# A change to a kernel

A Trainium2 kernel in raw Bass. Each change is traced through the code before it is run; then its result is given, and at the end why.

## The inputs

From the reference program:

~~~python
D_MODEL = 1024
BATCH = 1
SEQ = 256
DEPTH = 1
DEC_BATCH = 8
DEC_SEQ = 8
PAST_LEN = 2048
PAGE_SIZE = 128
SSD_D_INNER = D_MODEL
SSD_HEADDIM = 64
SSD_HEADS = SSD_D_INNER // SSD_HEADDIM
SSD_GROUPS = 2
SSD_STATE = 128
SSD_CONV = 4
SSD_CHUNK = 128
SSD_CONV_DIM = SSD_D_INNER + 2 * SSD_GROUPS * SSD_STATE
S5_WIDTH = D_MODEL
S5_GROUP = 16
S5_GROUPS = S5_WIDTH // S5_GROUP
S5_STATE = 64
IN_PROJ_SPLITS = (
    SSD_D_INNER,
    SSD_D_INNER + SSD_CONV_DIM,
    SSD_D_INNER + SSD_CONV_DIM + SSD_HEADS,
    SSD_D_INNER + SSD_CONV_DIM + SSD_HEADS + S5_WIDTH,
    SSD_D_INNER + SSD_CONV_DIM + SSD_HEADS + S5_WIDTH + D_MODEL,
)
IN_PROJ_DIM = SSD_D_INNER + SSD_CONV_DIM + SSD_HEADS + S5_WIDTH + 2 * D_MODEL
MEM_LEN = 256
MEM_HEADS = 4
MEM_HEAD_DIM = D_MODEL // MEM_HEADS
MOE_GROUPS = 4
MOE_EXPERTS_PER_GROUP = 8
MOE_TOP_K = 2
MOE_D_FF = D_MODEL // 2
NORM_EPS = 1e-6
kernel_name = 'hybrid_ssd_s5_memxattn_hmoe_step'
~~~

The reference program's inputs, by name, type and shape:

~~~text
x_prompt: float32 [1, 256, 1024]
x_sample: float32 [8, 8, 1024]
state_conv: float32 [1, 8, 3, 1536]
state_ssd: float32 [1, 8, 16, 64, 128]
state_s5_re: float32 [1, 8, 64, 64]
state_s5_im: float32 [1, 8, 64, 64]
cache_mem_k: float32 [1, 8, 256, 4, 256]
cache_mem_v: float32 [1, 8, 256, 4, 256]
mem_prompt: float32 [1, 256, 1024]
norm_mix_g: float32 [1, 1024]
w_in: float32 [1, 1024, 5648]
conv_w: float32 [1, 4, 1536]
conv_b: float32 [1, 1536]
ssd_dt_bias: float32 [1, 16]
ssd_a_log: float32 [1, 16]
ssd_d: float32 [1, 16]
ssd_norm_g: float32 [1, 1024]
w_ssd_branch: float32 [1, 1024, 1024]
s5_lambda_re: float32 [1, 64, 64]
s5_lambda_im: float32 [1, 64, 64]
s5_log_step: float32 [1, 64]
s5_b_re: float32 [1, 64, 64, 16]
s5_b_im: float32 [1, 64, 64, 16]
s5_c_re: float32 [1, 64, 16, 64]
s5_c_im: float32 [1, 64, 16, 64]
s5_d: float32 [1, 1024]
w_glu: float32 [1, 1024, 2048]
b_glu: float32 [1, 2048]
w_mix_out: float32 [1, 1024, 1024]
norm_mem_q_g: float32 [1, 1024]
norm_mem_kv_g: float32 [1, 1024]
w_mem_q: float32 [1, 1024, 1024]
w_mem_k: float32 [1, 1024, 1024]
w_mem_v: float32 [1, 1024, 1024]
w_mem_o: float32 [1, 1024, 1024]
norm_ffn_g: float32 [1, 1024]
w_router_group: float32 [1, 1024, 4]
b_router_group: float32 [1, 4]
w_router_expert: float32 [1, 1024, 32]
b_router_expert: float32 [1, 32]
w_exp_gate: float32 [1, 4, 8, 1024, 512]
w_exp_up: float32 [1, 4, 8, 1024, 512]
w_exp_down: float32 [1, 4, 8, 512, 1024]
norm_final_g: float32 [1024]
~~~

## The kernel

This version passes the check below. Parts that the changes do not touch are left out, as marked.

~~~python
from contextlib import ExitStack
import concourse.bass as bass
from concourse import mybir
F32 = mybir.dt.float32
F32R = mybir.dt.float32r
I32 = mybir.dt.int32
ACT = mybir.ActivationFunctionType
ALU = mybir.AluOpType
AX = mybir.AxisListType
P = 128
D = 1024
KT = D // P
NP, NS = 256, 64
T = NP + NS
NB, LS = 8, 8
ROWS = (128, 128, 64)
NC = 3
CD = 1536
CT = CD // P
HEADS, HD = 16, 64
STATE = 128
S5G, S5K, S5N = 64, 16, 64
NST = S5G * S5N // P
MEM, MH, MD = 256, 4, 256
NG, NE, TOPF = 4, 8, 512
EPS = 1e-6
TWO_PI = 6.283185307179586
PI = 3.1415925
BLK = 512
CH = 2048
RAW = 6
PAIR = 4
CHUNKS = [(x, part, half) for x, part in ((0, 0), (0, 1), (1, 0), (1, 1), (0, 2), (1, 2)) for half in range(2)]
NCH = len(CHUNKS)
GCH = NCH * NE // 2
CD0, LO0 = 8, RAW
RING = 6
STAT_SLOTS = 3
COL = {"z": 0, "xbc": D, "dt": D + CD, "u5": D + CD + HEADS, "ga": D + CD + HEADS + D, "gb": D + CD + HEADS + 2 * D}
V_MIX, V_SSD, V_Q, V_KV, V_FFN, V_D5, V_GLU, V_CW, V_CB = 0, 8, 16, 24, 32, 40, 48, 64, 112
BLOCKS = (
# ... lines 42 to 54 left out
BIDX = {b[0]: n for n, b in enumerate(BLOCKS)}
FILL = (
# ... lines 57 to 60 left out
LATE = {24: ["ko00", "ko01"], 25: ["ko10", "ko11"], 26: ["dtT"], 27: ["dt3"], 29: ["cs"]}
def plan():
# ... lines 63 to 66 left out
    j += [f"u5{m}" for m in range(KT)]
    j += [f"bt{q}" for q in range(4)] + [f"ct{q}" for q in range(4)]
    for st in range(NST):
        j += [f"bu{st}r", f"bu{st}i"]
# ... lines 71 to 75 left out
    for c in range(NC):
        j += [f"tr{c}0", f"tr{c}1", f"tb{c}", f"cb{c}"]
    j += ["s00", "s01"]
    j += [f"csb0{c}" for c in range(NC)] + ["h00a", "h00b"]
# ... lines 80 to 98 left out
    for b in range(NB):
        j += [f"kt{b}{i}" for i in range(4)] + [f"sp{b}", f"ot{b}"]
    j += [f"o{n}{c}" for n in range(2) for c in range(NC)]
    j += [f"ft{c}{h}" for c in range(NC) for h in range(2)]
    j += ["lg", "rk"]
    return j
PLAN = plan()
RB = 6
BANK = {job: (n % RB, n // RB) for n, job in enumerate(PLAN)}
assert len(BANK) == len(PLAN)
LAST = {}
for _n, _k in (("u5", KT), ("xbc", CT), ("mk", KT), ("z", KT), ("ga", KT), ("sb", KT), ("gb", KT), ("q", KT)):
    for _i in range(_k // 4):
        LAST[f"{_n}{_i}"] = f"{_n}{4 * _i + 3}"
for _i in range(2):
    LAST[f"mv{_i}"] = f"mv{2 * _i + 1}"
    LAST[f"gv{_i}"], LAST[f"gg{_i}"] = f"gv{4 * _i + 3}", f"gg{4 * _i + 3}"
    LAST[f"mx{_i}"], LAST[f"o{_i}"] = f"mx{_i}{NC - 1}", f"o{_i}{NC - 1}"
SEMS = (
    "ld_par ld_x ld_mem ld_small ld_s5 ld_st0 ld_st1 ld_st2 ld_st3 ld_kv0 ld_kv1 ld_h ld_fin "
    "dve act pool consts rows ss var rs0 xn s5w s5c s5par bx cx inj "
    "tab_ready tab_used scan s5rot sl y5_full y5_free convout xc "
    "dtx sp_e dt_ready cs_in wdec etot bblk csd csm mt y_done ysq yr yn glu_used "
    "hn2 nmax pexp sb_full ob_full osb zeroed rt_a rt_e rt_oh npass "
    "fin_y pg gx_full gx_free xhi xlo chunk_done hi lo sil hh t_full hthi htlo y_free sc_full sc_free rgdec fin fy "
    "out_v out_k out_s5 out_cv out_st0 out_st1 out_st2 out_st3 out_hl out_y0 out_y1 out_y2"
).split()
def layer(nc, a, o):
    ctx = ExitStack()
    with ctx:
        def sb(name, shape, dt=F32):
            return ctx.enter_context(nc.sbuf_tensor(name, shape, dt))
        def sem(name):
            return ctx.enter_context(nc.semaphore(name))
        ring_at = (nc.sbuf_base + 31) // 32 * 32
        ring = sb("ring", [P, RING * 4096])
        work_at = (nc.sbuf_base + 31) // 32 * 32
        work = sb("work", [P, 23500])
        def rounded(name, at, cols):
            return nc.alloc_sbuf_tensor_at(name, [P, cols], F32R, offset=at)
        wsplit = rounded("wsplit", ring_at, PAIR * 2 * CH)
        xsplit = rounded("xsplit", work_at + 4 * 9984, 2 * D)
        hsplit = rounded("hsplit", work_at + 4 * 14080, 4 * TOPF)
        slots = [ring[:, 4096 * i:4096 * (i + 1)] for i in range(RING)]
        def w(at, *dims):
            n = 1
            for d in dims:
                n *= d
            v = work[:, at:at + n]
            return view(v, dims)
        def r(at, *dims):
            n = 1
            for d in dims:
                n *= d
            at += STAT_SLOTS * 4096
            return view(ring[:, at:at + n], dims)
        def view(v, dims):
            names = "abcd"[:len(dims)]
            if len(dims) == 1:
                return v
            kw = {names[i]: dims[i] for i in range(len(dims) - 1)}
            return v.rearrange(f"p ({' '.join(names)}) -> p {' '.join(names)}", **kw)
# ... lines 161 to 163 left out
        before = sb("before", [P, P])
        upto_s = sb("upto_s", [NS, NB, LS])
        same_s = sb("same_s", [NS, NB, LS])
        neg = sb("neg", [P, P])
        neg_s = sb("neg_s", [NS, NB, LS])
        iota = sb("iota", [P, P])
        half2 = sb("half2", [P, 2])
# ... lines 171 to 194 left out
        psum = [ctx.enter_context(nc.psum_tensor(f"bank{i}", [P, 512], F32)) for i in range(8)]
# ... lines 196 to 200 left out
        def bank(job):
            return psum[BANK[job][0]]
        def got(eng, job):
            b, turn = BANK[job]
            eng.wait_ge(full[b], turn + 1)
        def done(eng, job):
            b, turn = BANK[job]
            eng.wait_ge(free[b], turn + 1)
        def emptied(ins, job):
            ins.then_inc(free[BANK[job][0]], 1)
# ... lines 211 to 217 left out
        st_nat = w(7168, 2, 2, P)
        cv_nat = w(7680, CD)
        memraw = w(9216, 2, D)
        junk = w(11264, D)
        lamrow = w(12288, 3, P)
        vecrow = w(12672, P)
        ddrow = w(12800, P)
        lsrow = w(12928, 2)
        dd8 = w(12930, 2)
        xcT = w(9216, CT, T)
        mnT = w(13056, KT, MEM)
        bnat = w(15104, 2, NST, S5K)
        bx = w(16128, 2, NST, 2, S5K)
        cnat = w(18176, 2, KT, S5N)
        cx = w(19200, 2, KT, 2, S5N)
        tmp512 = w(21248, 512)
        inj = w(22784, 2, NB, NST)
        h0s = w(21760, 2, NB, NST)
        tab = [r(2560 * i, 2, 4, T) for i in range(2)]
        bT = r(5120, KT, 2, P)
        cT = r(7168, KT, 2, P)
        tabtmp = r(9216, 2, 4, P)
        cvin = [r(10240 + 347 * i, 347) for i in range(2)]
        cvout = [r(10934 + 344 * i, 344) for i in range(2)]
        sl = r(11622, 2, 9 * NST)
        ub = [w(15104 + 640 * i, 2, T) for i in range(2)]
        m1 = w(16384, 2, T)
        m2 = w(17024, 2, T)
        wb = [w(17664 + 640 * i, 2, T) for i in range(2)]
        n1 = w(18944, 2, T)
        n2 = w(19584, 2, T)
        sbuf = [w(20224 + 640 * i, 2, T) for i in range(3)]
        rm = [w(22144 + 320 * i, T) for i in range(2)]
        kout = w(13056, 2, D)
        s5out = w(15104, 6, P)
        ncout = w(16128, CD)
        xdt = r(0, NC, D)
        wx = r(3072, NC, D)
        bblk = r(6144, 2, NB, P)
        hbuf = [r(8192, NB, P), r(10240, NB, P), w(15616, NB, P), w(16640, NB, P)]
        h0T = r(9216, NB, P)
        s0T = r(11264, D)
        hl = r(8192, D)
# ... lines 261 to 264 left out
        cbT = w(19968, NC, 2, P)
        dm = [[w(20736 + 1280 * i, 4, P), w(21248 + 1280 * i, 4, P), w(21760 + 1280 * i, 4, NS)] for i in range(2)]
        ytmp = w(23300, 192)
        dsm = sb("dsm", [P, 12, NC, HEADS])
# ... lines 269 to 310 left out
        def wblock(name, c0):
            return a[name][0][:, c0:c0 + BLK].rearrange("(k p) n -> p k n", p=P)
        def blk(name):
            return slots[BIDX[name] % STAT_SLOTS].rearrange("p (k n) -> p k n", k=KT)
        def load_passes(eng):
            eng.wait_ge(s["npass"], 1)
            return eng.value_load(np_i[0:1, 0:1], min_val=1, max_val=NC)
        def squares(act, n0):
            for c in range(NC):
                R = ROWS[c]
                act.activation(hn[0:R], h[0:R, c], ACT.Square, accum_out=ss[0:R, c:c + 1]).then_inc(s["ss"], 1)
                act.wait_ge(s["ss"], n0 + c + 1)
        def keep_last(act, st):
            act.wait_ge(s["s5rot"], st + 1)
            v = sl.rearrange("p r (q s) -> p r q s", q=9)
            act.activation(v[:, :, 0:1, st], sbuf[st % 3][:, :, NP - 1:NP], ACT.Copy)
            act.activation(v[:, :, 1:9, st], sbuf[st % 3][:, :, NP:T].rearrange("p r (b l) -> p r b l", b=NB)[:, :, :, LS - 1],
                           ACT.Copy).then_inc(s["sl"], 1)
        @block.sync
        def _(sp):
            sp.dma_start(xt[:, 0:2, :], a["x_prompt"][0].rearrange("(c p) d -> p c d", p=P)).then_inc(s["ld_x"], 16)
            sp.dma_start(xt[0:NS, 2, :], a["x_sample"].rearrange("b l d -> (b l) d")).then_inc(s["ld_x"], 16)
            def load_block(n):
                name, weight, c0 = BLOCKS[n]
                if n >= STAT_SLOTS:
                    got(sp, LAST[BLOCKS[n - STAT_SLOTS][0]])
                sp.dma_start(slots[n % STAT_SLOTS].rearrange("p (k n) -> p k n", k=KT), wblock(weight, c0)).then_inc(
                    w_in_sem[n % STAT_SLOTS], 16)
# ... lines 339 to 341 left out
            for n in range(2, BIDX["ga0"] + 1):
                load_block(n)
            sp.wait_ge(s["y5_full"], NST)
            done(sp, "s5o1")
            for t in range(KT):
# ... lines 347 to 353 left out
            for n in range(BIDX["ga1"], len(BLOCKS)):
                load_block(n)
                if BLOCKS[n][0] == "gb1":
                    sp.wait_ge(s["yn"], KT)
                    sp.dma_start(h[:, 0:2, :], a["x_prompt"][0].rearrange("(c p) d -> p c d", p=P)).then_inc(s["ld_h"], 16)
                    sp.dma_start(h[0:NS, 2, :], a["x_sample"].rearrange("b l d -> (b l) d")).then_inc(s["ld_h"], 16)
            sp.wait_ge(s["glu_used"], KT)
            sp.wait_ge(s["out_hl"], 16)
# ... lines 362 to 392 left out
        def _(pool):
            n = [0]
            def q(ins):
                n[0] += 1
                ins.then_inc(s["pool"], 1)
                pool.wait_ge(s["pool"], n[0])
            def keep(v, pattern, base, cm, fill, op=ALU.is_ge):
                q(pool.affine_select(out=v, in_=v, compare_op=op, fill=fill, base=base, pattern=pattern,
                                     channel_multiplier=cm))
# ... lines 402 to 412 left out
            keep(upto_s[:, :, :], [[-LS, NB], [0, LS]], 0, 1, 0.0)
            keep(neg_s[:, :, :], [[LS, NB], [1, LS]], 0, -1, -1e30)
            keep(neg_s[:, :, :], [[-LS, NB], [0, LS]], 0, 1, -1e30)
            keep(same_s[:, :, :], [[-LS, NB], [0, LS]], 0, 1, 0.0)
            keep(same_s[:, :, :], [[LS, NB], [0, LS]], LS - 1, -1, 0.0)
            keep(sel16[:, :, :], [[-32, 4], [-16, 2]], 0, 1, 0.0)
            keep(sel16[:, :, :], [[32, 4], [16, 2]], 15, -1, 0.0)
            q(pool.memset(half2[0:64, 0:1], 1.0))
            q(pool.memset(half2[64:128, 1:2], 1.0))
            q(pool.memset(start[:, 0:1], 0.0))
            pool.memset(start[:, NP:T].rearrange("p (b l) -> p b l", b=NB)[:, :, 0], 0.0).then_inc(s["consts"], 1)
            pool.wait_ge(s["s5par"], 1)
            def tables(oc):
                tb = tab[oc % 2]
                if oc >= 2:
                    pool.wait_ge(s["s5rot"], 4 * (oc - 1))
                    pool.wait_ge(s["tab_used"], 4 * (oc - 1))
                js = slice(4 * oc, 4 * oc + 4)
                pool.memset(tb[:, 0, :, 0:1], 1.0)
                q(pool.memset(tb[:, 1, :, 0:1], 0.0))
                q(pool.tensor_copy(tb[:, :, :, 1], e[:, 0, :, js]))
                for k in range(1, 8):
                    m = 2 ** k
                    new, old = tb[:, :, :, m:2 * m], tb[:, :, :, 0:m]
                    er = e[:, k, 0, js].unsqueeze(1).unsqueeze(3).to_broadcast([P, 2, 4, m])
                    ei = e[:, k, 1, js].unsqueeze(1).unsqueeze(3).to_broadcast([P, 2, 4, m])
                    pool.tensor_tensor(new, old, er, ALU.mult)
                    q(pool.tensor_tensor(tabtmp[:, :, :, 0:m], old, ei, ALU.mult))
                    pool.tensor_tensor(new[:, 0], new[:, 0], tabtmp[:, 1, :, 0:m], ALU.subtract)
                    q(pool.tensor_tensor(new[:, 1], new[:, 1], tabtmp[:, 0, :, 0:m], ALU.add))
                for ri in range(2):
                    ins = pool.tensor_copy(tb[:, ri, :, NP:T].rearrange("p j (b l) -> p j b l", b=NB),
                                           tb[:, ri, :, 0:LS].unsqueeze(2).to_broadcast([P, 4, NB, LS]))
                ins.then_inc(s["tab_ready"], 1)
            tables(0)
            tables(1)
            for st in range(NST):
                tb, j = tab[st // 4 % 2], st % 4
                cs_ = tb[:, 0:1, j].to_broadcast([P, 2, T])
                sn_ = tb[:, 1:2, j].to_broadcast([P, 2, T])
                pool.wait_ge(s["scan"], 2 * st + 2)
                pool.wait_ge(s["tab_ready"], max(2, st // 4 + 1))
                if st:
                    pool.wait_ge(s["s5rot"], st)
                pool.tensor_tensor(n1, wb[st % 2], cs_, ALU.mult)
                q(pool.tensor_tensor(n2, wb[st % 2], sn_, ALU.mult))
                if st >= 3:
                    pool.wait_ge(s["y5_full"], st - 2)
                    pool.wait_ge(s["sl"], st - 2)
                pool.tensor_tensor(sbuf[st % 3][:, 0], n1[:, 0], n2[:, 1], ALU.subtract)
                pool.tensor_tensor(sbuf[st % 3][:, 1], n1[:, 1], n2[:, 0], ALU.add).then_inc(s["s5rot"], 1)
                if st % 4 == 3 and st // 4 + 2 < NST // 4:
                    tables(st // 4 + 2)
            done(pool, "mv3")
            pool.dma_start(o["mv"][0, 0].rearrange("(c p) a d -> p c (a d)", p=P), vm).then_inc(s["out_v"], 16)
            done(pool, "ko11")
            done(pool, "ko10")
            pool.dma_start(o["mk"][0, 0].rearrange("(c p) a d -> p c (a d)", p=P), kout).then_inc(s["out_k"], 16)
            done(pool, "s5o1")
            done(pool, "s5o0")
            for ri, part in enumerate(("re", "im")):
                pool.dma_start(o[part + "p"].rearrange("l b (s h) n -> (l b s) (h n)", h=2),
                               s5out[0:NST, ri]).then_inc(s["out_s5"], 16)
# ... lines 476 to 488 left out
            for c in range(NC):
# ... lines 490 to 492 left out
                else:
                    pool.dma_start(o["ys"].rearrange("b l d -> (b l) d"), fy[c % 2][0:NS]).then_inc(s["out_y2"], 16)
            for name, v in (("out_v", 16), ("out_k", 16), ("out_s5", 96), ("out_cv", 32), ("out_hl", 16), ("out_st0", 32),
                            ("out_st1", 32), ("out_st2", 32), ("out_st3", 32), ("out_y0", 16), ("out_y1", 16), ("out_y2", 16)):
                pool.wait_ge(s[name], v)
        @block.scalar
        def _(act):
            n = [0]
            def q(ins):
                n[0] += 1
                ins.then_inc(s["act"], 1)
                act.wait_ge(s["act"], n[0])
            def rows(dst, src, sem_):
                act.dma_start(dst, src).then_inc(s[sem_], 16)
# ... lines 507 to 530 left out
            def root(use, k=5):
                act.wait_ge(s["var"], use + 1)
                q(act.activation(rs0[:, 0:k], var[:, 0:k], ACT.Ln))
                act.activation(rs0[:, 0:k], rs0[:, 0:k], ACT.Exp, scale=-0.5).then_inc(s["rs0"], 1)
            act.wait_ge(s["consts"], 1)
            act.wait_ge(s["ld_x"], 32)
            for c in range(NC):
                R = ROWS[c]
# ... lines 539 to 564 left out
            def fill_evac(kind, m):
                job = f"{kind}{m}"
                got(act, job)
                if kind == "xbc":
                    if m >= 2:
                        act.wait_ge(s["convout"], m - 1)
                    dst = cvin[m % 2]
                    act.activation(dst[:, 3:3 + NP], bank(job)[:, 0:NP], ACT.Copy)
# ... lines 573 to 578 left out
            def conv_silu(m):
                act.wait_ge(s["convout"], m + 1)
                v = cvout[m % 2]
                act.activation(xcT[:, m, 0:NP], v[:, 0:NP], ACT.Silu)
                src = v[:, 256:344].rearrange("p (b l) -> p b l", b=NB)[:, :, 3:11]
                act.activation(xcT[:, m, NP:T].rearrange("p (b l) -> p b l", b=NB), src, ACT.Silu).then_inc(s["xc"], 1)
            act.wait_ge(s["inj"], 1)
            for st in range(NST):
                got(act, f"bu{st}r")
                if st >= 2:
                    act.wait_ge(s["scan"], 2 * (st - 1))
                act.activation(rm[st % 2], start[:, :], ACT.Copy, scale=s5p[:, 3, st:st + 1])
                emptied(act.activation(ub[st % 2][:, 0], bank(f"bu{st}r")[:, 0:T], ACT.Copy), f"bu{st}r")
# ... lines 592 to 600 left out
                if st == 26:
                    act.wait_ge(s["convout"], CT)
                    act.wait_ge(s["xc"], CT)
                    got(act, "dtT")
                    emptied(act.activation(dtS[0:HEADS], bank("dtT")[0:HEADS, 0:T], ACT.Copy), "dtT")
# ... lines 606 to 633 left out
            for c in range(NC):
                R = ROWS[c]
# ... lines 636 to 643 left out
            def decay(i):
                for c in range(NC):
                    act.wait_ge(s["csd"], 3 * i + c + 1)
                    d_ = dm[i % 2][c][0:ROWS[c]]
                    act.activation(d_, d_, ACT.Exp).then_inc(s["csm"], 1)
# ... lines 649 to 755 left out
                        def silu(x):
                            act.wait_ge(s["chunk_done"], b2 + (2, 6)[x] + CD0)
                            act.activation(sil[x], psum[x][:, :], ACT.Silu).then_inc(s["sil"], 1)
                        def ht(x):
                            act.wait_ge(s["t_full"], (rr * NG + g) * NE + 2 * two + x + 1)
                            act.activation(hthi[x].rearrange("p j n -> p (j n)"), psum[4][:, :], ACT.Copy).then_inc(s["hthi"], 1)
# ... lines 762 to 776 left out
        def _(pe):
            at = [0]
            def take(job):
                assert PLAN[at[0]] == job, (PLAN[at[0]], job)
                at[0] += 1
                b, turn = BANK[job]
                if turn:
                    pe.wait_ge(free[b], turn)
                return psum[b]
            def end(ins, job):
                ins.then_inc(full[BANK[job][0]], 1)
            def tr(out, in_, rows=P):
                return nc.tensor.transpose(out, in_, ident[0:rows, 0:rows])
            def have(block_):
                k = BIDX[block_]
                pe.wait_ge(w_in_sem[k % STAT_SLOTS], 16 * (k // STAT_SLOTS + 1))
            def proj(kind, m, src, N):
                job = f"{kind}{m}"
                b = take(job)
                if m % 4 == 0:
                    have(f"{kind}{m // 4}")
                wv = blk(f"{kind}{m // 4}")
                for k in range(KT):
                    ins = nc.tensor.matmul(b[:, 0:N], wv[:, k, P * (m % 4):P * (m % 4 + 1)], src[:, k, 0:N],
                                           start=(k == 0), stop=(k == KT - 1))
                end(ins, job)
            def proj_tok(job, block_, src, c, R):
                b = take(job)
                wv = blk(block_)
                for k in range(KT):
                    ins = nc.tensor.matmul(b[0:R, :], src[:, k, P * c:P * c + R], wv[:, k, :],
                                           start=(k == 0), stop=(k == KT - 1))
                end(ins, job)
# ... lines 810 to 817 left out
            for i, (kind, c) in enumerate([("x", c) for c in range(NC)] + [("m", c) for c in range(2)]):
                R = ROWS[c] if kind == "x" else P
# ... lines 820 to 839 left out
            for t_, src in (("bt", bx), ("ct", cx)):
                pe.wait_ge(s["bx"] if t_ == "bt" else s["cx"], 1)
                for i in range(4):
                    b = take(f"{t_}{i}")
# ... lines 844 to 855 left out
            def s5_out(st):
                ft, i = st // 4, st % 4
                yb = psum[6 + ft % 2]
                pe.wait_ge(s["s5rot"], st + 1)
                if i == 0 and ft >= 2:
                    pe.wait_ge(s["y5_free"], ft - 1)
                for ri in range(2):
                    ins = nc.tensor.matmul(yb[32 * i:32 * i + 32, 0:T], cT[:, ft, ri, 32 * i:32 * i + 32],
                                           sbuf[st % 3][:, ri], start=(ri == 0), stop=(ri == 1))
                ins.then_inc(s["y5_full"], 1)
            up = [upto[:, :], upto[:, :], upto_s[:, :, :].rearrange("p b l -> p (b l)")]
            al = [ones[:, :], ones[:, :], same_s[:, :, :].rearrange("p b l -> p (b l)")]
            for st in range(NST):
# ... lines 869 to 897 left out
                if st == 27:
                    b = take("dt3")
                    done(pe, "dtT")
                    for c in range(NC):
                        R = ROWS[c]
                        ins = tr(b[0:R, HEADS * c:HEADS * (c + 1)], dtS[0:HEADS, P * c:P * c + R], HEADS)
                    end(ins, "dt3")
                if st == 29:
                    b = take("cs")
                    pe.wait_ge(s["dt_ready"], 1)
                    for c in range(NC):
                        R = ROWS[c]
# ... lines 910 to 916 left out
            s5_out(NST - 1)
            pe.wait_ge(s["sl"], NST)
            b = take("s5o0")
            for ri in range(2):
# ... lines 921 to 926 left out
            end(ins, "s5o1")
            pe.wait_ge(s["convout"], CT)
            for i in range(3):
                b = take(f"nc{i}")
# ... lines 931 to 933 left out
            def cum_rows(out, c, head, M):
                R = ROWS[c]
                return nc.tensor.matmul(out, dtA[0:R, c, head:head + 1].to_broadcast([R, M]), up[c], start=True, stop=True)
# ... lines 937 to 941 left out
            for i in range(2):
# ... lines 943 to 946 left out
                end(ins, f"ecp{i}")
            pe.wait_ge(s["xc"], CT)
            for c in range(NC):
                R, c0 = ROWS[c], P * c
# ... lines 951 to 969 left out
            def decays(i):
                for c in range(NC):
                    R = ROWS[c]
                    b = take(f"csb{i}{c}")
                    for j in range(4):
                        ins = cum_rows(b[0:R, P * j:P * j + R], c, 4 * i + j, R)
                    end(ins, f"csb{i}{c}")
            def old_states(t):
                pe.wait_ge(s[f"ld_st{t % 4}"], 16 * (t // 4 + 1))
                for hf, k in (("a", 0), ("b", 4)):
                    b = take(f"h0{t}{hf}")
                    for j in range(4):
                        ins = tr(b[:, P * j:P * (j + 1)], hbuf[t % 4][:, k + j])
                    end(ins, f"h0{t}{hf}")
# ... lines 984 to 1035 left out
            for m in range(KT):
                proj("gb", m, hnT, T)
            pe.wait_ge(s["y5_free"], KT)
            for i in range(2):
                for kind in ("gv", "gg"):
# ... lines 1041 to 1047 left out
            def norm_tr(kind, use):
                for c in range(NC):
                    R = ROWS[c]
                    pe.wait_ge(s["hn2"], 3 * use + c + 1)
                    for hf in range(2):
                        b = take(f"{kind}{c}{hf}")
                        src = hn if kind == "hq" else tn[:, c]
                        for j in range(4):
                            ins = tr(b[:, P * j:P * j + R], src[0:R, P * (4 * hf + j):P * (4 * hf + j + 1)], R)
                        end(ins, f"{kind}{c}{hf}")
                done(pe, f"{kind}20")
                done(pe, f"{kind}21")
# ... lines 1060 to 1084 left out
            for bb in range(NB):
                K, V = kv[bb % 2][:, 0], kv[bb % 2][:, 1]
# ... lines 1087 to 1130 left out
            for c in range(NC):
                R = ROWS[c]
# ... lines 1133 to 1139 left out
            for c in range(NC):
                R = ROWS[c]
# ... lines 1142 to 1152 left out
            with pe.Fori(0, npass) as rr:
                pe.wait_ge(s["pg"], rr + 1)
                for k in range(KT):
# ... lines 1156 to 1159 left out
                    for c in range(NC):
                        R = ROWS[c]
# ... lines 1162 to 1164 left out
                for g in range(NG):
                    pe.wait_ge(s["gx_free"], rr * 13 + KT + g - 3)
                    for c in range(NC):
                        R = ROWS[c]
# ... lines 1169 to 1171 left out
                for g in range(NG):
                    for c in range(NC):
                        R = ROWS[c]
# ... lines 1175 to 1184 left out
                        def split_product(bank_, hi_, lo_, wh, wl, start, stop):
                            nc.tensor.matmul(bank_, hi_, wh, start=start, stop=False)
                            nc.tensor.matmul(bank_, hi_, wl, start=False, stop=False)
                            return nc.tensor.matmul(bank_, lo_, wh, start=False, stop=stop)
                        def turn(x):
                            pe.wait_ge(s["hh"], e2 + x + 3)
                            pe.wait_ge(s["hthi"], e2 + x + 1)
                            pe.wait_ge(s["htlo"], e2 + x + 1)
                            for j in range(4):
                                ins = tr(psum[4][:, P * j:P * (j + 1)], hh[x][:, P * j:P * (j + 1)])
                            ins.then_inc(s["t_full"], 1)
# ... lines 1196 to 1235 left out
        def _(dve):
            n = [0]
            def q(ins):
                n[0] += 1
                ins.then_inc(s["dve"], 1)
                dve.wait_ge(s["dve"], n[0])
            TT, TS, STT = dve.tensor_tensor, dve.tensor_scalar, dve.scalar_tensor_tensor
            def root(use, k=5):
                TS(var[:, 0:k], ss[:, 0:k], 1.0 / D, EPS, ALU.mult, ALU.add).then_inc(s["var"], 1)
                dve.wait_ge(s["var"], use + 1)
                dve.wait_ge(s["rs0"], use + 1)
                q(TT(rs1[:, 0:k], rs0[:, 0:k], rs0[:, 0:k], ALU.mult))
                q(TT(rs1[:, 0:k], rs1[:, 0:k], var[:, 0:k], ALU.mult))
                q(TS(rs1[:, 0:k], rs1[:, 0:k], -0.5, 1.5, ALU.mult, ALU.add))
                q(TT(rs[:, 0:k], rs0[:, 0:k], rs1[:, 0:k], ALU.mult))
# ... lines 1251 to 1256 left out
            dve.tensor_copy(ddrow[0:KT].rearrange("p (h n) -> p h n", h=2),
                            dd8[0:KT].unsqueeze(2).to_broadcast([KT, 2, 64])).then_inc(s["rows"], 1)
            got(dve, "par")
            dve.tensor_copy(vec[:, :], bank("par")[:, 0:124])
# ... lines 1261 to 1265 left out
            for i, (kind, c) in enumerate([("x", c) for c in range(NC)] + [("m", c) for c in range(2)]):
                R = ROWS[c] if kind == "x" else P
# ... lines 1268 to 1292 left out
            q(TT(redc, redc, t0, ALU.add))
            TS(redc, redc, PI, -PI, ALU.min, ALU.max).then_inc(s["s5w"], 1)
            dve.wait_ge(s["s5c"], 3)
            er, ei = e[:, 0, 0], e[:, 0, 1]
# ... lines 1297 to 1318 left out
            q(TT(t2, t0, li, ALU.mult))
            q(TT(t1, t1, t2, ALU.subtract))
            q(TT(ci, t1, den, ALU.mult))
            dve.wait_ge(s["ld_s5"], 16 * 7)
            crb, cib = (v.unsqueeze(2).to_broadcast([P, NST, S5K]) for v in (cr, ci))
            tm = view(tmp512, (NST, S5K))
            tm2 = view(junk[:, 0:512], (NST, S5K))
            for ri in range(2):
                q(TT(tm, bnat[:, ri], crb, ALU.mult))
                q(TT(tm2, bnat[:, 1 - ri], cib, ALU.mult))
                q(TT(tm, tm, tm2, ALU.subtract if ri == 0 else ALU.add))
                for h_ in range(2):
                    ins = TS(bx[:, ri, :, h_], tm, half2[:, h_:h_ + 1], None, ALU.mult)
                    if ri == 1 and h_ == 1:
                        ins.then_inc(s["bx"], 1)
                    else:
# ... lines 1335 to 1339 left out
            done(dve, "s5h")
            lb = [v.unsqueeze(1).to_broadcast([P, NB, NST]) for v in (lbr, lbi)]
            tj = view(tmp512[:, 0:256], (NB, NST))
            for ri in range(2):
                q(TT(inj[:, ri], h0s[:, ri], lb[0], ALU.mult))
                q(TT(tj, h0s[:, 1 - ri], lb[1], ALU.mult))
                ins = TT(inj[:, ri], inj[:, ri], tj, ALU.subtract if ri == 0 else ALU.add)
                if ri == 0:
                    q(ins)
            ins.then_inc(s["inj"], 1)
            dve.wait_ge(s["inj"], 1)
            def conv(m):
                job = f"xbc{m}"
                done(dve, job)
                vi, vo = cvin[m % 2], cvout[m % 2]
                if m >= 2:
                    dve.wait_ge(s["xc"], m - 1)
                q(dve.tensor_copy(vi[:, 259:347].rearrange("p (b l) -> p b l", b=NB)[:, :, 0:3],
                                  cst[:, m].rearrange("p (b t) -> p b t", b=NB)))
                q(TS(vo, vi[:, 0:344], vec[:, V_CW + m:V_CW + m + 1], vec[:, V_CB + m:V_CB + m + 1], ALU.mult, ALU.add))
                for k in range(1, 4):
                    q(STT(out=vo, in0=vi[:, k:k + 344], scalar=vec[:, V_CW + CT * k + m:V_CW + CT * k + m + 1], in1=vo,
                          op0=ALU.mult, op1=ALU.add))
                dve.tensor_copy(last3[:, m, 0:3], vi[:, 256:259])
                dve.tensor_copy(last3[:, m, 3:27].rearrange("p (b t) -> p b t", b=NB),
                                vi[:, 259:347].rearrange("p (b l) -> p b l", b=NB)[:, :, 8:11]).then_inc(s["convout"], 1)
            def y5_read(ft):
                dve.wait_ge(s["y5_full"], 4 * ft + 4)
                STT(out=u5T[:, ft], in0=u5T[:, ft], scalar=vec[:, V_D5 + ft:V_D5 + ft + 1], in1=psum[6 + ft % 2][:, 0:T],
                    op0=ALU.mult, op1=ALU.add).then_inc(s["y5_free"], 1)
            for st in range(NST):
                tb, j = tab[st // 4 % 2], st % 4
                cs_ = tb[:, 0:1, j].to_broadcast([P, 2, T])
                sn_ = tb[:, 1:2, j].to_broadcast([P, 2, T])
                dve.wait_ge(s["tab_ready"], st // 4 + 1)
                done(dve, f"bu{st}i")
                done(dve, f"bu{st}r")
                if st:
                    dve.wait_ge(s["scan"], 2 * st)
                TT(m1, ub[st % 2], cs_, ALU.mult)
                q(TT(m2, ub[st % 2], sn_, ALU.mult))
                TT(m1[:, 0], m1[:, 0], m2[:, 1], ALU.add).then_inc(s["tab_used"], 1)
                q(TT(m1[:, 1], m1[:, 1], m2[:, 0], ALU.subtract))
                first = m1[:, :, NP:T].rearrange("p r (b l) -> p r b l", b=NB)[:, :, :, 0]
                q(TT(first, first, inj[:, :, :, st], ALU.add))
                if st >= 2:
                    dve.wait_ge(s["s5rot"], st - 1)
                for ri in range(2):
                    ins = dve.tensor_tensor_scan(wb[st % 2][:, ri], rm[st % 2], m1[:, ri], 0.0, ALU.mult, ALU.add)
                    ins.then_inc(s["scan"], 1)
                if 1 <= st <= CT:
                    conv(st - 1)
                if st % 4 == 2 and st > 4:
                    y5_read(st // 4 - 1)
                if st == 27:
                    got(dve, "dt3")
                    dve.wait_ge(s["ld_small"], 16 * 7)
                    TT(dtx[:, 0:2], bank("dt3")[:, 0:32].rearrange("p (c n) -> p c n", c=2),
                       dtb[:, :].unsqueeze(1).to_broadcast([P, 2, HEADS]), ALU.add)
                    emptied(TT(dtx[0:NS, 2], bank("dt3")[0:NS, 32:48], dtb[0:NS, :], ALU.add), "dt3")
                    done(dve, "dt3")
                    q(TS(dtm, dtx, -1.0, None, ALU.mult))
                    TT(dte, dtx, dtm, ALU.min).then_inc(s["dtx"], 1)
                if st == 28:
                    dve.wait_ge(s["dtx"], 1)
                    q(TS(dtm, dtx, 0.0, None, ALU.max))
                    dve.wait_ge(s["sp_e"], 2)
                    q(TT(dt_, dtm, dtl, ALU.add))
                    STT(out=dtA, in0=dt_, scalar=-1.0, in1=anegb.unsqueeze(1).to_broadcast([P, NC, HEADS]),
                        op0=ALU.mult, op1=ALU.mult).then_inc(s["dt_ready"], 1)
                if st == 29:
                    got(dve, "cs")
                    for dst, c0 in ((csk, 0), (tot, 48)):
                        dve.tensor_copy(dst[:, 0:2], bank("cs")[:, c0:c0 + 32].rearrange("p (c n) -> p c n", c=2))
                        ins = dve.tensor_copy(dst[0:NS, 2], bank("cs")[0:NS, c0 + 32:c0 + 48])
                    emptied(ins, "cs")
                    done(dve, "cs")
                    TT(dtl, tot, csk, ALU.subtract).then_inc(s["cs_in"], 1)
            y5_read(KT - 1)
            dve.wait_ge(s["wdec"], 1)
            q(TT(wend, wend, dt_, ALU.mult))
            dve.wait_ge(s["s5rot"], NST)
            dve.wait_ge(s["sl"], NST)
            for c in range(NC):
                R = ROWS[c]
                for i in range(2):
                    job = f"tr{c}{i}"
                    got(dve, job)
                    src = bank(job)[0:R, :].rearrange("p (n d) -> p n d", n=8)
                    cols, hs = slice(512 * i, 512 * i + 512), slice(8 * i, 8 * i + 8)
                    TT(xdt[0:R, c, cols].rearrange("p (n d) -> p n d", n=8), src,
                       dt_[0:R, c, hs].unsqueeze(2).to_broadcast([R, 8, HD]), ALU.mult)
                    emptied(TT(wx[0:R, c, cols].rearrange("p (n d) -> p n d", n=8), src,
                               wend[0:R, c, hs].unsqueeze(2).to_broadcast([R, 8, HD]), ALU.mult), job)
            done(dve, "tb2")
            for g in range(2):
                ins = TT(bblk[0:NS, g], btok[0:NS, 2, g].unsqueeze(1).to_broadcast([NS, NB, P]),
                         same_s[:, :, 0:1].to_broadcast([NS, NB, P]), ALU.mult)
            ins.then_inc(s["bblk"], 1)
            done(dve, "cb2")
# ... lines 1440 to 1444 left out
            def gaps(i):
                for c in range(NC):
                    R, job, d_ = ROWS[c], f"csb{i}{c}", dm[i % 2][c][0:ROWS[c]]
                    got(dve, job)
                    if i >= 2:
                        got(dve, f"yi{2 * i - 3}")
                    emptied(TT(d_, bank(job)[0:R, :].rearrange("p (n l) -> p n l", n=4)[:, :, 0:R],
                               csk[0:R, c, 4 * i:4 * i + 4].unsqueeze(2).to_broadcast([R, 4, R]), ALU.subtract), job)
                    done(dve, job)
                    mask = neg[:, :] if c < 2 else neg_s[:, :, :].rearrange("p b l -> p (b l)")
                    TT(d_, d_, mask.unsqueeze(1).to_broadcast([R, 4, R]), ALU.add).then_inc(s["csd"], 1)
            gaps(0)
            for i in range(4):
                g = i // 2
                for c in range(NC):
                    R, d_ = ROWS[c], dm[i % 2][c][0:ROWS[c]]
                    dve.wait_ge(s["csm"], 3 * i + c + 1)
                    TT(d_, d_, cbT[0:R, c, g, 0:R].unsqueeze(1).to_broadcast([R, 4, R]), ALU.mult).then_inc(s["mt"], 1)
                if i < 3:
                    gaps(i + 1)
# ... lines 1465 to 1520 left out
            def norm(kind, use, gain, dst):
                dve.wait_ge(s["ss"], 5 + 3 * use)
                root(use, 3)
                for c in range(NC):
                    R = ROWS[c]
# ... lines 1526 to 1535 left out
            def minus_max(src):
                q(dve.reduce_max(att[:, 3:4], src, AX.X))
                TS(att[:, 0:1], att[:, 3:4], -1.0, None, ALU.mult).then_inc(s["nmax"], 1)
# ... lines 1539 to 1583 left out
            def top(i):
                return rt[:, i, :, 0:1]
            def wide(v, k):
                return v.to_broadcast([P, NC, k])
            def first_max(src, k, mx, out):
                q(dve.tensor_reduce(top(mx), src, AX.X, ALU.max))
                q(TT(rt[:, 3, :, 0:k], src, wide(top(mx), k), ALU.is_equal))
                q(STT(out=rt[:, 5, :, 0:k], in0=rt[:, 3, :, 0:k], scalar=-99.0,
                      in1=iota[:, 0:k].unsqueeze(1).to_broadcast([P, NC, k]), op0=ALU.mult, op1=ALU.add))
                q(dve.tensor_reduce(top(6), rt[:, 5, :, 0:k], AX.X, ALU.min))
                return TT(rt[:, out, :, 0:k], rt[:, 5, :, 0:k], wide(top(6), k), ALU.is_equal)
# ... lines 1595 to 1597 left out
            oh = rt[:, 4, :, 0:NG]
            TT(rt[:, 1, :, 0:NG], lgG, wide(top(0), NG), ALU.subtract).then_inc(s["rt_a"], 1)
            q(TT(rte.rearrange("p c (g e) -> p c g e", g=NG), lgE.rearrange("p c (g e) -> p c g e", g=NG),
                 oh.unsqueeze(3).to_broadcast([P, NC, NG, NE]), ALU.mult))
# ... lines 1602 to 1604 left out
            q(first_max(rt[:, 13], NE, 14, 15))
            TT(top(11), top(14), top(9), ALU.subtract).then_inc(s["rt_a"], 1)
            dve.wait_ge(s["rt_e"], 1)
            q(dve.tensor_reduce(top(7), rt[:, 2, :, 0:NG], AX.X, ALU.add))
# ... lines 1609 to 1628 left out
            with dve.Fori(0, npass) as rr:
# ... lines 1630 to 1633 left out
                with dve.Fori(0, NG) as g:
# ... lines 1635 to 1637 left out
                    dve.wait_ge(s["xhi"], grp + 1)
                    TT(xlo, xg[:, bass.ds(g, 1)].rearrange("p g k l -> p (g k) l"), xhi.bitcast(F32), ALU.subtract).then_inc(
                        s["xlo"], 1)
                    for two in range(NE // 2):
                        b2, e2 = base + two * NCH, grp * NE + 2 * two
                        def hidden(x):
                            dve.wait_ge(s["chunk_done"], b2 + (4, 8)[x] + CD0)
                            dve.wait_ge(s["sil"], e2 + x + 1)
                            STT(out=hh[x], in0=sil[x], scalar=cg[:, bass.ds(g * NE + 2 * two + x, 1)], in1=psum[2 + x][:, :],
                                op0=ALU.mult, op1=ALU.mult).then_inc(s["hh"], 1)
                        def ht(x):
                            dve.wait_ge(s["hthi"], e2 + x + 2)
                            TT(htlo[x].rearrange("p j n -> p (j n)"), psum[4][:, :],
                               hthi[x].rearrange("p j n -> p (j n)").bitcast(F32), ALU.subtract).then_inc(s["htlo"], 1)
                        for pos in range(NCH):
                            if pos == 7:
# ... lines 1654 to 1656 left out
                            dve.wait_ge(s["hi"], b2 + pos + 1)
                            TT(wlo[pos % PAIR], raw[pos % RAW], whi[pos % PAIR].bitcast(F32), ALU.subtract).then_inc(s["lo"], 1)
                            if two == 0 and pos == 3:
                                dve.wait_ge(s["chunk_done"], base + CD0)
# ... lines 1661 to 1672 left out
                for i in range(2):
                    for c in range(NC):
# ... lines 1675 to 1677 left out
                        TT(v, v, psum[k % 2][0:R, :], ALU.add).then_inc(s["sc_free"], 1)
                TS(rg[:, :, :], rg[:, :, :], float(P), None, ALU.subtract).then_inc(s["rgdec"], 1)
                dve.wait_ge(s["rgdec"], rr + 1)
            q(TS(rs1[:, 0:1], rs[:, 0:1], 1.0, None, ALU.mult))
# ... lines 1682 to 1685 left out
            for c in range(NC):
                R = ROWS[c]
# ... lines 1688 to 1691 left out
_INS = [
# ... lines 1693 to 1699 left out
_OUTS = [
# ... lines 1701 to 1704 left out
def kernel(**inputs):
# ... lines 1706 to 1711 left out
    for name in _INS:
        x = _np.ascontiguousarray(inputs[name])
        arrays[f"in_{name}_dram"] = x
        a[name] = nc.dram_tensor(f"in_{name}_dram", x.shape, _mybir.dt.from_np(x.dtype), kind="ExternalInput").ap()
    for name, shape in _OUTS:
        o[name] = nc.dram_tensor(f"out_{name}_dram", shape, _mybir.dt.float32, kind="ExternalOutput").ap()
# ... lines 1718 to 1721 left out
~~~

## The check

Each version is built for the chip and then run in the instruction-level simulator with its race detector on. The run must end, and the outputs must be finite and agree with the reference within bounds. A version can fail by a data race, a semaphore race, a deadlock, NaN or inf, wrong values, a read of memory that it has not written, or a refusal by the build. The simulator fills memory that was never written with NaN and refuses most reads of bytes that still belong to an earlier tile.

## Change 1, to the kernel above

~~~diff
--- before.py
+++ after.py
@@ -117,7 +117,7 @@
 SEMS = (
     "ld_par ld_x ld_mem ld_small ld_s5 ld_st0 ld_st1 ld_st2 ld_st3 ld_kv0 ld_kv1 ld_h ld_fin "
     "dve act pool consts rows ss var rs0 xn s5w s5c s5par bx cx inj "
-    "tab_ready tab_used scan s5rot sl y5_full y5_free convout xc "
+    "tab_half tab_ready tab_used scan s5rot sl y5_full y5_free convout xc "
     "dtx sp_e dt_ready cs_in wdec etot bblk csd csm mt y_done ysq yr yn glu_used "
     "hn2 nmax pexp sb_full ob_full osb zeroed rt_a rt_e rt_oh npass "
     "fin_y pg gx_full gx_free xhi xlo chunk_done hi lo sil hh t_full hthi htlo y_free sc_full sc_free rgdec fin fy "
@@ -236,7 +236,8 @@
         tab = [r(2560 * i, 2, 4, T) for i in range(2)]
         bT = r(5120, KT, 2, P)
         cT = r(7168, KT, 2, P)
-        tabtmp = r(9216, 2, 4, P)
+        tabtmp = r(9216, 2, 4, NS)
+        tabtmp2 = w(16384, 2, 4, P)
         cvin = [r(10240 + 347 * i, 347) for i in range(2)]
         cvout = [r(10934 + 344 * i, 344) for i in range(2)]
         sl = r(11622, 2, 9 * NST)
@@ -431,7 +432,7 @@
                 pool.memset(tb[:, 0, :, 0:1], 1.0)
                 q(pool.memset(tb[:, 1, :, 0:1], 0.0))
                 q(pool.tensor_copy(tb[:, :, :, 1], e[:, 0, :, js]))
-                for k in range(1, 8):
+                for k in range(1, 7):
                     m = 2 ** k
                     new, old = tb[:, :, :, m:2 * m], tb[:, :, :, 0:m]
                     er = e[:, k, 0, js].unsqueeze(1).unsqueeze(3).to_broadcast([P, 2, 4, m])
@@ -443,7 +444,7 @@
                 for ri in range(2):
                     ins = pool.tensor_copy(tb[:, ri, :, NP:T].rearrange("p j (b l) -> p j b l", b=NB),
                                            tb[:, ri, :, 0:LS].unsqueeze(2).to_broadcast([P, 4, NB, LS]))
-                ins.then_inc(s["tab_ready"], 1)
+                ins.then_inc(s["tab_half"], 1)
             tables(0)
             tables(1)
             for st in range(NST):
@@ -451,7 +452,7 @@
                 cs_ = tb[:, 0:1, j].to_broadcast([P, 2, T])
                 sn_ = tb[:, 1:2, j].to_broadcast([P, 2, T])
                 pool.wait_ge(s["scan"], 2 * st + 2)
-                pool.wait_ge(s["tab_ready"], max(2, st // 4 + 1))
+                pool.wait_ge(s["tab_ready"], st // 4 + 1)
                 if st:
                     pool.wait_ge(s["s5rot"], st)
                 pool.tensor_tensor(n1, wb[st % 2], cs_, ALU.mult)
@@ -1367,11 +1368,24 @@
                 dve.wait_ge(s["y5_full"], 4 * ft + 4)
                 STT(out=u5T[:, ft], in0=u5T[:, ft], scalar=vec[:, V_D5 + ft:V_D5 + ft + 1], in1=psum[6 + ft % 2][:, 0:T],
                     op0=ALU.mult, op1=ALU.add).then_inc(s["y5_free"], 1)
+            def double_tables(oc):
+                dve.wait_ge(s["tab_half"], oc + 1)
+                if oc >= 2:
+                    dve.wait_ge(s["scan"], 8 * oc)
+                tb, js = tab[oc % 2], slice(4 * oc, 4 * oc + 4)
+                new, old = tb[:, :, :, P:2 * P], tb[:, :, :, 0:P]
+                er = e[:, 7, 0, js].unsqueeze(1).unsqueeze(3).to_broadcast([P, 2, 4, P])
+                ei = e[:, 7, 1, js].unsqueeze(1).unsqueeze(3).to_broadcast([P, 2, 4, P])
+                TT(new, old, er, ALU.mult)
+                q(TT(tabtmp2, old, ei, ALU.mult))
+                TT(new[:, 0], new[:, 0], tabtmp2[:, 1], ALU.subtract)
+                TT(new[:, 1], new[:, 1], tabtmp2[:, 0], ALU.add).then_inc(s["tab_ready"], 1)
+                dve.wait_ge(s["tab_ready"], oc + 1)
+            double_tables(0)
             for st in range(NST):
                 tb, j = tab[st // 4 % 2], st % 4
                 cs_ = tb[:, 0:1, j].to_broadcast([P, 2, T])
                 sn_ = tb[:, 1:2, j].to_broadcast([P, 2, T])
-                dve.wait_ge(s["tab_ready"], st // 4 + 1)
                 done(dve, f"bu{st}i")
                 done(dve, f"bu{st}r")
                 if st:
@@ -1389,6 +1403,8 @@
                     ins.then_inc(s["scan"], 1)
                 if 1 <= st <= CT:
                     conv(st - 1)
+                if st % 4 == 3 and st < NST - 1:
+                    double_tables(st // 4 + 1)
                 if st % 4 == 2 and st > 4:
                     y5_read(st // 4 - 1)
                 if st == 27:
~~~

### Trace

**Step 1. The diff, hunk by hunk.**
- `SEMS` gains `tab_half`.
- `tabtmp` shrinks from `r(9216, 2, 4, P)` to `r(9216, 2, 4, NS)`. New `tabtmp2 = w(16384, 2, 4, P)` takes 1024 work columns, 16384 to 17408.
- Pool `tables(oc)` runs `k` in 1..6 instead of 1..7, so it fills columns 0..127 of the prompt part.
- Its last copy increments `tab_half` instead of `tab_ready`.
- The Pool's rotation wait on `tab_ready` goes from `max(2, st // 4 + 1)` to `st // 4 + 1`.
- DVE gains `double_tables(oc)`, which writes `tab[oc % 2][:, :, :, 128:256]`, uses `tabtmp2` and increments `tab_ready`. It is called with 0 before the loop and with `st // 4 + 1` at st = 3, 7, ..., 27. The DVE wait on `tab_ready` at the head of each st is removed.

**Step 2. Shapes of the shrunken Pool part.** The largest `k` is 6, so m = 64 and `tabtmp[:, :, :, 0:64]` fits NS = 64 exactly. Columns 0 and 1 are set by hand, and k = 1..6 fills 2..127. The sample part `NP:T` copies columns 0:8, which exist. Columns 128..255 come from `double_tables` with `e[:, 7]`, the factor for m = 128. `old`, `er` and `tabtmp2` are all [P, 2, 4, 128]. Values and shapes agree with the former k = 7 trip.

**Step 3. Operands on DVE.** `TT(new, old, er, ...)` has two SBUF inputs, both starting at partition 0, so they start in the same quadrant, and the dtype is fp32. The cross-term goes through `q`, which waits for its completion before the two combining operations. The first `TT` into `new` is older on the same queue, which is strict FIFO by the Trainium skill's PSUM page, and the `q` wait covers the later instruction. The closing `dve.wait_ge(s["tab_ready"], oc + 1)` stands in for the removed head wait.

**Step 4. Counts on `tab_half` and `tab_ready`.** Each has one incrementing engine: Pool for `tab_half`, DVE for `tab_ready`. Pool calls `tables` for oc = 0, 1, then after st = 3, 7, ..., 23 for oc = 2..7: eight increments. DVE calls `double_tables` for oc = 0, then 1..7 at st = 3..27: eight increments. At st = 31, `st < NST - 1` is false. Pool at st = 31 waits for `tab_ready` 8, which is met.

**Step 5. Does the new order deadlock?** DVE at st = 7 waits for `tab_half` 3, which is `tables(2)`, run after Pool st = 3. That needs `s5rot` 4 and `tab_used` 4, both produced by trips 0..3. Pool st = 3 needs `scan` 8 and `tab_ready` 1, already given. In the middle, `double_tables(4)` at st = 15 needs `tables(4)` after Pool st = 11, with `scan` 24 and `tab_ready` 3, and DVE is past both. It also needs `y5_full` 9 from PE, whose `y5_free` demand at ft = 2 is 1, given by `y5_read(0)` at st = 6. The last, oc = 7 at st = 27, needs Pool st = 23. No cycle appears in the printed waits.

**Step 6. Table reuse.** For oc = 2, `double_tables` rewrites columns 128..255 of `tab[0]`. Pool's own reads of the old table are covered because `tables(2)` first waits for `s5rot` 4, and `tab_half` follows. DVE's own reads at st = 0..3 are older and covered by `wait_ge(s["scan"], 16)`. Closed.

**Step 7. `tabtmp2` against `m1` and `m2`.** `m1` is 16384..17024 and `m2` is 17024..17664, so the scratch lies on both. For oc >= 2 the wait on `scan` 8·oc equals 2·(st + 1), so the scans that read `m1` are finished. For oc = 1 at st = 3 there is no `scan` wait, but `conv(2)` runs between with several `q` waits on instructions younger than the scans on the in-order DVE queue. The next trip's `TT(m1, ...)` comes after the `tab_ready` wait. This overlap is covered.

**Step 8. What else lives at 16384..17408?** `bx = w(16128, 2, NST, 2, S5K)` is 2·32·2·16 = 2048 columns, 16128..18176. All of `tabtmp2` lies inside `bx`. The reader of `bx` is PE: `for t_, src in (("bt", bx), ("ct", cx))` with `pe.wait_ge(s["bx"] ...)` and `take(f"bt{i}")` for i = 0..3. In the old code DVE's first write there was `TT(m1, ...)` at st = 0, after `done(dve, "bu0i")`. `PLAN` puts `bt` and `ct` before `bu0r` and `bu0i`, so this ordered the write behind the transposes.

**Step 9. Does any wait order `double_tables(0)` after the `bt` transposes?** The call now stands before `done(dve, f"bu{st}i")`. The DVE waits after the `bx` signal and ahead of its `TT(tabtmp2, ...)`, apart from the `q` waits on DVE's own `dve` semaphore, are the following:
- `inj` 1, incremented by DVE itself.
- `done(dve, "s5h")`. The printed plan runs u5, bt, ct, bu with no `s5h` between, and `inj` must exist before ACT empties any `bu`. This places `s5h` in the unprinted head of the plan, before u5, so its emptying says nothing about `bt`.
- `tab_half` 1, from Pool. `tables(0)` waits for `s5par` and has no wait on PE.

Lines 1335 to 1339, around the making of `cx`, are left out. The printed part shows no need there for PE to have finished `bt`.

**Step 10. Can the overlap occur?** DVE signals `bx` 1, then makes `cx` and `inj`, then enters `double_tables(0)`. PE must first finish u5, eight projections of eight matmuls fed by weight blocks, then take `bt0`..`bt3`. Those takes may wait for banks emptied by ACT. Nothing makes DVE wait for that. If DVE gets there first, `bT` receives table products instead of B values. If it does not, the read and the write are still unordered. The Trainium skill's architecture page states that the engines are independent and synchronize only through semaphores, so elapsed time closes nothing.

**Step 11. Other overlaps.** `cx` begins at 19200, `bnat` ends at 16128, and `tmp512` and `inj` are above 21248, so none meets `tabtmp2`. The smaller `tabtmp` stays inside its old range.

**Step 12. Weighing.** Counts, shapes, table reuse and the scratch-to-`m1` overlap close. The open place is the first DVE write of `tabtmp2` over `bx` while PE's `bt` transposes still have to read it, since the old guard `done(dve, "bu0i")` now comes later. The forecast is a race report on these bytes. Wrong values would be the consequence, but the race detector meets the unordered pair first.

Verdict before the run: it fails with a data race (chance of passing: 5 in 100).

### Result

The version failed with a data race.

~~~text
RaceCondition: Single-core race (core 0)
READ(work) without proper synchronization with prior op WRITE(work) which is DVE instruction #104, but this READ is only synchronized with DVE instructions through #92.
Prior Instruction I-6187 : DVE TensorTensor out=[dt.float32@work_set+16384:[[23500, 128], [1, 1024]]] in=[dt.float32@ring_set+12288:[[24576, 128], [320, 8], [1, 128]], dt.float32@e_set+480:[[512, 128], [0, 2], [1, 4], [0, 128]]] op=AluOpType.mult  update:S[dve]++1
Current Instruction I-2703 :  PE Matmult out=[dt.float32@bank3_set+128:[[512, 128], [1, 128]]] in=[dt.float32@ident_set:[[128, 128], [1, 128]], dt.float32@work_set+17152:[[23500, 128], [1, 128]]] start_tensor_calc=True stop_tensor_calc=True is_transpose=True tile_size=(128, 128) tile_position=(0, 0) 
~~~

## Trying a fix

Steps 8 to 10 found this. DVE #104 is `TT(tabtmp2, old, ei, ALU.mult)` of `double_tables(0)`: 16384 to 17408, with `e_set+480`, the `e[:, 7, 1]` factor. PE transposes `bx` from 17152, ordered only behind DVE #92. A repair can hold that write until the `bt` transposes have read.

~~~diff
--- before.py
+++ after.py
@@ -1382,4 +1382,5 @@
                 TT(new[:, 1], new[:, 1], tabtmp2[:, 0], ALU.add).then_inc(s["tab_ready"], 1)
                 dve.wait_ge(s["tab_ready"], oc + 1)
+            done(dve, "bu0i")
             double_tables(0)
             for st in range(NST):
~~~

PE runs `bt0` to `bt3` before `bu0i`, and ACT empties `bu0i` only after PE fills it, so the wait places the scratch write behind every read of `bx`. No cycle arises: ACT needs `inj`, already signalled, and nothing before `bu0i` needs `tab_ready`. Later calls follow trips that write `m1` and `m2` there. The remaining risk is a fault that this early stop hid, such as the trip-3 call without a `scan` wait, or a wait in left-out lines. Chance of passing: 88 in 100.

The patched version passed the check.

The pass confirms that the added wait orders the scratch write behind PE's `bt` reads (the patched version was not run on a chip). It cures the fault but orders more than needed: `got(dve, "bt3")` would do, while `bu0i` also waits for its matmuls and emptying. That ACT empties `bu0i`, and that nothing before it needs `tab_ready`, rested on left-out lines.

## Why change 1 failed

The deciding rule is from the Trainium skill's architecture page: engines run in parallel and synchronize only through semaphores, and unsynchronized access to one memory is a real hazard, so a chip could be harmed too. In the passing kernel DVE's first write on these columns after it had built `bx` was `TT(m1, ...)` at st = 0, behind `done(dve, f"bu{st}i")`, and `PLAN` places `bt` before `bu0i`.

The trace in hindsight. The forecast was right, and by the true cause. Steps 8 and 9 decided it, and both hold. Recounted: `bx` has 2·32·2·16 = 2048 columns and `tabtmp2` 1024; `tab_half` and `tab_ready` get eight increments each; the `scan` wait is 16 at st = 7.

Step 9 rested partly on left-out lines (1335 to 1339 and the head of `plan`); the message settles that nothing there orders the pair.

The pass of the patched version agrees with steps 4 to 7, which found no fault in counts, waits or table reuse, and shows that no second fault was hidden from the check.

To carry over. When a new scratch buffer is placed over the addresses of existing work buffers, list every earlier tenant of those columns and its readers and writers on other engines. Then check whether the wait that held back the old first writer, or another that orders those accesses first, stands before the new first write.
